# A change to a kernel

A Trainium2 kernel in Tile. Each change is traced through the code before it is run; then its result is given, and at the end why.

## The inputs

From the reference program:

~~~python
D_MODEL = 1024
BATCH = 1
SEQ = 256
DEPTH = 2
MLA_HEADS = 6
MLA_Q_RANK = 384
MLA_KV_RANK = 256
MLA_NOPE = 64
MLA_ROPE = 32
MLA_QK = MLA_NOPE + MLA_ROPE
MLA_V = 64
DIFF_HEADS = 4
DIFF_QK = 64
DIFF_V = 2 * DIFF_QK
GQA_HEADS = 6
GQA_KV_HEADS = 2
GQA_GROUP = GQA_HEADS // GQA_KV_HEADS
GQA_DIM = 64
GRID_W = 64
Q_BLOCK = 128
ROPE_THETA = 10000.0
EPS = 1e-6
FFN_HIDDEN = -(-(8 * D_MODEL) // (3 * 256)) * 256
IN_SIZES = [
    MLA_Q_RANK, MLA_KV_RANK, MLA_ROPE,
    DIFF_HEADS * 2 * DIFF_QK, DIFF_HEADS * 2 * DIFF_QK, DIFF_HEADS * DIFF_V,
    GQA_HEADS * GQA_DIM, GQA_KV_HEADS * GQA_DIM, GQA_KV_HEADS * GQA_DIM,
]
IN_WIDTH = sum(IN_SIZES)
IN_OFFSETS = [int(v) for v in np.cumsum(IN_SIZES)[:-1]]
MIX_WIDTH = MLA_HEADS * MLA_V + DIFF_HEADS * DIFF_V + GQA_HEADS * GQA_DIM
HEAD_DIM = 64
NA_HEADS = 8
NA_WIDTH = NA_HEADS * HEAD_DIM
NA_KH_MAX = 8
NA_KW = 16
NA_QCOLS = 16
NA_KCOLS = NA_QCOLS + NA_KW
SW_HEADS = 8
SW_KV_HEADS = 2
SW_WINDOW = 128
def setup_inputs(seed=0):
    out = dict(first_inputs(seed))
    for name, value in second_inputs(seed + 1).items():
        if name != "x":
            out[name + "_2"] = value
    return out
def setup_inputs(seed=0):
    import zlib
    import numpy as np
    out = dict(_drawn_inputs(seed))
    spreads = {}
    factors = {'mla_q_norm': 8.0,
     'mla_kv_norm': 8.0,
     'mla_q_gain': 8.0,
     'mla_k_gain': 8.0,
     'diff_q_gain': 4.109,
     'diff_k_gain': 3.832,
     'diff_out_gain': 4.325,
     'gqa_q_gain': 8.0,
     'gqa_k_gain': 8.0,
     'ffn_norm': 3.022,
     'emb_ln_g_2': 7.748,
     'emb_ln_b_2': 7.743,
     'b_gate_2': 34.288,
     'na_rpb_2': 8.0,
     'sw_sink_2': 64.0}
    for name, (base, spread) in spreads.items():
        noise = np.random.default_rng([zlib.crc32(name.encode()), seed]).standard_normal(out[name].shape)
        drawn = base * np.exp(spread * noise) if base else spread * noise
        out[name] = __import__('jax').numpy.asarray(drawn.astype(out[name].dtype))
    for name, factor in factors.items():
        out[name] = (out[name] * factor).astype(out[name].dtype)
    return out
~~~

## The kernel

This version passes the check below. Parts that the changes do not touch are left out, as marked.

~~~python
import math
from contextlib import ExitStack
import numpy as np
import concourse.bacc as bacc
import concourse.bass as bass
import concourse.tile as tile
from concourse import mybir
from concourse.bass_utils import run_bass_kernel_spmd
F32 = mybir.dt.float32
F32R = mybir.dt.float32r
I32 = mybir.dt.int32
AF = mybir.ActivationFunctionType
OP = mybir.AluOpType
AX = mybir.AxisListType.X
PSUM = bass.MemoryType.PSUM
D = 1024
L = 2
FF = 2816
FFE = 3584
NE = 8
EPS = 1e-6
LN_EPS = 1e-5
ALPHA = (2 * L) ** 0.25
NEG = -1e30
SLOTS = 128
# ... lines 26 to 47 left out
TABS = _o
CST_W = dict(ident=128, ltri=128, ones=128, iota=128, tie=64)
CST_O = {}
# ... lines 51 to 56 left out
UAHEAD = 9
W1 = (1.0, 0.75, 0.8, 1.0)
W2 = (1.12, 1.12)
class Feed:
    def __init__(self, nc, wsp, rings):
        self.nc, self.wsp, self.rings = nc, wsp, rings
        self.units, self.pieces = [], []
        self.raws, self.tiles = {}, {}
        self.nu = self.np = 0
    def plan(self, W, nk, c0, n, cap=1024, ring="r1", off=0):
# ... lines 67 to 70 left out
        for u in range(0, nk, kk):
            kn = min(kk, nk - u)
            self.units.append((W[u * 128:(u + kn) * 128, c0:c0 + n], kn, n, ring))
            for s in range(0, kn, sk):
                m = min(sk, kn - s)
                self.pieces.append((len(self.units) - 1, s, m, n))
                out.append((len(self.pieces) - 1, off + u + s, m))
        return out
    def load(self, upto):
        while self.nu < min(upto, len(self.units)):
            ap, kn, n, ring = self.units[self.nu]
            if ring not in self.rings:
                return
            raw = self.rings[ring].tile([128, kn, n], F32, name="raw", tag="raw")
            self.nc.sync.dma_start(raw, ap.rearrange("(k p) n -> p k n", p=128))
            self.raws[self.nu] = raw
            self.nu += 1
    def split(self, upto):
        while self.np < min(upto, len(self.pieces)):
            u, s, m, n = self.pieces[self.np]
            self.load(u + UAHEAD)
            if u not in self.raws:
                return
            raw = self.raws[u]
            hi = self.wsp.tile([128, m, n], F32R, name="whi", tag="whi")
            lo = self.wsp.tile([128, m, n], F32R, name="wlo", tag="wlo")
            self.nc.scalar.activation(hi, raw[:, s:s + m], AF.Copy)
            self.nc.vector.tensor_sub(lo, raw[:, s:s + m], hi.bitcast(F32))
# ... lines 99 to 103 left out
def drain(g):
    for _ in g:
        pass
class Fill:
    def __init__(self, gen):
        self.gen, self.spent, self.due, self.done, self.held = gen, 0.0, 0.0, set(), False
    def step(self):
# ... lines 111 to 115 left out
        if isinstance(c, str):
            self.done.add(c)
# ... lines 118 to 124 left out
        self.held = False
        self.due = max(self.due, self.spent)
    def drive(self, main, each):
        for _ in main:
# ... lines 129 to 131 left out
def build(tc, T, out, stop=None):
    with ExitStack() as ctx:
        _build(ctx, tc, T, out, stop)
def _build(ctx, tc, T, out, stop):
    nc = tc.nc
    V, S, P, G = nc.vector, nc.scalar, nc.tensor, nc.gpsimd
    cst = ctx.enter_context(tc.tile_pool(name="cst", bufs=1))
    ring = ctx.enter_context(tc.tile_pool(name="ring", bufs=5))
    wsp = ctx.enter_context(tc.tile_pool(name="wsp", bufs=5))
    sm = ctx.enter_context(tc.tile_pool(name="sm", bufs=4))
    rings = {"r1": ring}
    feed = Feed(nc, wsp, rings)
    X = cst.tile([128, 2, D], F32, name="X")
    xs = T["x"].rearrange("(t p) d -> p t d", p=128)
    nc.sync.dma_start(X[:, 0], xs[:, 0])
    cc = cst.tile([128, CSTS], F32, name="cc")
    S.dma_start(cc, T["cst"])
    nc.sync.dma_start(X[:, 1], xs[:, 1])
    C = {k: cc[:, CST_O[k]:CST_O[k] + w] for k, w in CST_W.items()}
    ident = C["ident"]
    cols = cst.tile([128, L, COLS], F32, name="cols")
    G.dma_start(cols, T["cols"])
    def col(l, k, i=0):
        o = COL_O[k] + i
        return cols[:, l, o:o + 1]
    def brow(dst, name, off, n):
        src = T[name]
        G.dma_start(dst, bass.AP(tensor=src.tensor, offset=src.offset + off, ap=[[0, 128], [1, n]]))
    rows = {}
    def row(l, k):
        return rows[l][:, ROW_O[k]:ROW_O[k] + ROW_W[k]]
    mhalf = cst.tile([128, 32], F32, name="mhalf")
    V.memset(mhalf, -0.5)
    def rsq(src, mul, add, name):
        shp = list(src.shape)
        n = int(np.prod(shp[1:]))
        t = sm.tile(shp, F32, name=name + "v", tag="rsqv")
        V.tensor_scalar(t, src, mul, add, op0=OP.mult, op1=OP.add)
        r = sm.tile(shp, F32, name=name, tag="rsqr")
        mh = mhalf[:, :n]
        if len(shp) == 3:
            mh = mh.rearrange("p (a b) -> p a b", a=shp[1])
        G.tensor_tensor(r, t, mh, op=OP.pow)
        return r
    def bc(ap, n):
        return ap[:, :, None].to_broadcast(list(ap.shape) + [n])
    def bc4(r, n):
        return r[:, :, :, None].to_broadcast(list(r.shape) + [n])
    def split_t(ps, hi, lo, g=None):
        if g is not None:
            S.activation(hi, ps, AF.Copy, scale=g)
            V.scalar_tensor_tensor(lo, ps, g, hi.bitcast(F32), op0=OP.mult, op1=OP.subtract)
        else:
# ... lines 185 to 196 stand in the diff
            return (act.tile([128, m, 256], F32R, name="th", tag="th", bufs=3),
                    act.tile([128, m, 256], F32R, name="tl", tag="tl", bufs=3))
        def xb_t(src, m, th, tl, t, g=None):
            ps = pp.tile([128, m, 128], F32, name="tps", tag="pp")
            for k in range(m):
                P.transpose(ps[:, k], src[:, k * 128:k * 128 + 128], ident)
            ts = slice(t * 128, t * 128 + 128)
            split_t(ps, th[:, :, ts], tl[:, :, ts], g)
        def xb(src, m, g=None):
            th, tl = tpair(m)
            for t in range(2):
                xb_t(src[:, t], m, th, tl, t, g)
            return th, tl
        def xgain(src, m, gain):
            th, tl = tpair(m)
            for k in range(m):
                ps = pp.tile([128, 256], F32, name="tps", tag="pp")
                for t in range(2):
                    P.transpose(ps[:, t * 128:t * 128 + 128], src[:, t, k * 128:k * 128 + 128], ident)
                split_t(ps, th[:, k], tl[:, k], gain(k))
            return th, tl
        def mm3(ps, xt, k, t, hi, lo, first, last):
            xh, xl = xt
            ts = slice(t * 128, t * 128 + 128)
            P.matmul(ps, xh[:, k, ts], hi, start=first, stop=False)
            P.matmul(ps, xh[:, k, ts], lo, start=False, stop=False)
            P.matmul(ps, xl[:, k, ts], hi, start=False, stop=last)
        def lin(xt, plan, n, evac, mid=None, at=8):
            nk = plan[-1][1] + plan[-1][2]
            cost = 6 * n / 2400
            ps = [pp.tile([128, n], F32, name="mmp", tag="pp") for _ in range(2)]
            if mid is None:
                for i, k0, m in plan:
                    hi, lo = feed.get(i)
                    for j in range(m):
                        k = k0 + j
                        for t in range(2):
                            mm3(ps[t], xt[k // 4], k % 4, t, hi[:, j], lo[:, j], k == 0, k == nk - 1)
# ... lines 235 to 238 left out
            for t in range(2):
                for i, k0, m in plan:
                    hi, lo = feed.get(i, plan[0][0] + 5)
                    for j in range(m):
# ... lines 243 to 245 left out
                        mm3(ps[t], xt()[k // 4], k % 4, t, hi[:, j], lo[:, j], k == 0, k == nk - 1)
# ... lines 247 to 250 left out
        def lin_t(xbs, plans, evac, mid=None, at=4, after=None, before=None):
            ps = [[pp.tile([128, 512], F32, name="mmp", tag="pp") for _ in range(2)] for _ in range(2)]
            nb = len(plans)
            def mm(i, xt, t, k, hi, lo, m):
                for j in range(2):
                    js = slice(j * 512, j * 512 + 512)
                    mm3(ps[j][t], xt, k, t, hi[:, 0, js], lo[:, 0, js], i == 0 and k == 0, i == nb - 1 and k == m - 1)
            nxt = xbs[0]()
            for i, plan in enumerate(plans):
                cur = nxt
                m = len(plan)
                if i < nb - 1 and not (i == 0 and mid):
                    for q, (p, k, _) in enumerate(plan):
                        hi, lo = feed.get(p)
# ... lines 265 to 270 left out
                for t in range(2):
                    for q, (p, k, _) in enumerate(plan):
                        hi, lo = feed.get(p, plan[0][0] + 5)
# ... lines 274 to 289 left out
        def headsq(src, nh, d, name):
            o = sm.tile([128, 2, nh], F32, name=name, tag="hssq")
            m = nh if nh * d <= 512 else nh // 2
            for h in range(0, nh, m):
                j = hd.tile([128, 2, m, d], F32, name="hsq", tag="big")
                S.activation(j, src[:, :, h:h + m], AF.Square)
                V.tensor_reduce(o[:, :, h:h + m], j, axis=AX, op=OP.add)
            return o
        class Norm:
            def __init__(self, i, gname=None, goff=0):
                self.i = i
                self.g = tok([128, D], "ng")
                self.r, self.xg, self.st = [None, None], [None, None], [None, None]
                if i is None:
                    brow(self.g, gname, goff, D)
                else:
                    self.b = tok([128, D], "nb_")
                    brow(self.g, "lnrows", i * 2 * D, D)
                    brow(self.b, "lnrows", (i * 2 + 1) * D, D)
            def part(self, t, j):
                js = slice(j * 512, j * 512 + 512)
                if self.i is None:
                    if j == 0:
                        self.xg[t] = tok([128, D], "xg")
                        self.st[t] = sm.tile([128, 2], F32, name="xss", tag="xss")
                    V.tensor_mul(self.xg[t][:, js], X[:, t, js], self.g[:, js])
                    junk = hd.tile([128, 512], F32, name="junk", tag="big")
                    S.activation(junk, X[:, t, js], AF.Square, accum_out=self.st[t][:, j:j + 1])
                else:
                    if j == 0:
                        self.st[t] = sm.tile([128, 2, 6], F32, name="st", bufs=2)
                    V.bn_stats(self.st[t][:, j], X[:, t, js])
            def norm(self, t):
                if self.i is None:
                    o = sm.tile([128, 1], F32, name="xs1", tag="xs1")
                    V.tensor_add(o, self.st[t][:, 0:1], self.st[t][:, 1:2])
                    self.r[t] = rsq(o, 1.0 / D, EPS, "rx")
                    return
                mv = sm.tile([128, 2], F32, name="mv", bufs=2)
                V.bn_aggr(mv, self.st[t])
                r = rsq(mv[:, 1:2], 1.0, LN_EPS, "lnr")
                for j in range(2):
                    js = slice(j * 512, j * 512 + 512)
                    V.scalar_tensor_tensor(X[:, t, js], X[:, t, js], mv[:, 0:1], self.g[:, js],
                                           op0=OP.subtract, op1=OP.mult)
                for j in range(2):
                    js = slice(j * 512, j * 512 + 512)
                    V.scalar_tensor_tensor(X[:, t, js], X[:, t, js], r, self.b[:, js], op0=OP.mult, op1=OP.add)
            def xpose(self, t):
                if t == 0:
                    self.xt = [tpair(4), tpair(4)]
                src = X[:, t] if self.i is not None else self.xg[t]
                for b in range(2):
                    xb_t(src[:, b * 512:b * 512 + 512], 4, *self.xt[b], t)
            def resid(self, j, t, ps):
                js = slice(j * 512, j * 512 + 512)
                V.tensor_add(X[:, t, js], ps, X[:, t, js])
                self.part(t, j)
            def resid2(self, j, t, ps):
                js = slice(j * 512, j * 512 + 512)
                V.scalar_tensor_tensor(X[:, t, js], X[:, t, js], ALPHA, ps, op0=OP.mult, op1=OP.add)
                self.part(t, j)
        def qkT(q, k=None, kcol=None):
            ps = pp.tile([128, 2, 256], F32, name="qtp", tag="pp")
            srcs = [q] if k is None else [q, k]
            n, w = len(srcs), q(0).shape[-1]
# ... lines 356 to 366 left out
        def scores(q, qi, k, ki, rows_):
            sp = pp.tile([128, 2, 256], F32, name="sps", tag="pp")
            for t in range(2):
                ts = slice(t * 128, t * 128 + 128)
# ... lines 371 to 374 left out
        def softmax_e(sp, sc):
            mx = sm.tile([128, 2], F32, name="mx")
# ... lines 377 to 380 left out
            den = sm.tile([128, 2], F32, name="den")
# ... lines 382 to 387 left out
        def softmax_b(sp, bias, sink=None):
            e = hd.tile([128, 2, 258], F32, name="E2", tag="E", bufs=4)
            mx = sm.tile([128, 2], F32, name="mx")
# ... lines 391 to 398 left out
            den = sm.tile([128, 2], F32, name="den")
# ... lines 400 to 456 left out
        def rope(dst, src, tbl, nh, ng, f, pair=False):
# ... lines 458 to 515 left out
        PM = plan_moe(feed, T)
        def ffn(N, plan, M, evac, rstd):
            h = [tok([128, 2, n], "h") for _, n in FC]
            up, down = plan
            def hb(k0, m):
                th, tl = tpair(m)
                for t in range(2):
# ... lines 523 to 526 left out
                    ts = slice(t * 128, t * 128 + 128)
# ... lines 528 to 530 left out
            for ci, (c0, n) in enumerate(FC):
# ... lines 532 to 539 left out
                if ci == 0:
                    drain(lin(lambda: N.xt, up[ci][0], n, evg, lambda: N.xpose(1), 4 if rstd else 8))
                else:
                    drain(lin(N.xt, up[ci][0], n, evg))
                if ci == len(FC) - 1:
                    x0 = xbs[0]()
                drain(lin(N.xt, up[ci][1], n, evu))
            drain(lin_t([lambda: x0] + xbs[1:], down, evac, after=M.norm, before=lambda: M.xpose(0)))
# ... lines 548 to 550 left out
        def layer1(l, N):
# ... lines 552 to 562 left out
            def small():
                lv = row(l, "lam").rearrange("p (a b d) -> p a b d", a=2, b=2)
                lp = sm.tile([128, 2, 64], F32, name="lp", bufs=1)
                V.tensor_mul(lp, lv[:, :, 0], lv[:, :, 1])
                ls = sm.tile([128, 2], F32, name="ls", bufs=1)
                V.tensor_reduce(ls, lp, axis=AX, op=OP.add)
                le = sm.tile([128, 2], F32, name="le", bufs=1)
                S.activation(le, ls, AF.Exp)
                V.tensor_sub(nlam, le[:, 1:2], le[:, 0:1])
                V.tensor_scalar(nlam, nlam, 1.0, -linit, op0=OP.mult, op1=OP.add)
                V.tensor_mul(mcol, col(l, "gq"), col(l, "gk"))
                V.tensor_scalar(dcol, col(l, "dout"), 1.0 - linit, None, op0=OP.mult)
# ... lines 575 to 581 left out
            drain(lin(lambda: N.xt, p["gq"], 384, ev(gq), lambda: N.xpose(1), 4 if l else 8))
            drain(lin(N.xt, p["gkv"], 256, ev(gkv)))
# ... lines 584 to 594 left out
            drain(lin(N.xt, p["cq"], 384, ev(cq)))
# ... lines 596 to 620 left out
            st = {}
# ... lines 622 to 691 left out
            def msm(h):
                return lambda o: softmax_e(scores(o, 0, o, 1, slice(0, 96)), st["sq"][h // 3][:, :, h % 3])
# ... lines 694 to 697 left out
            oss = sm.tile([128, 2, 4], F32, name="oss", bufs=1)
            def dqk(h):
                hs = slice(h * 128, h * 128 + 128)
                return lambda: qkT(lambda t: st["dq"][:, t, hs], lambda t: st["dk"][:, t, hs])
            def dsm(h):
                def f(o):
                    es = [softmax_e(scores(o, 0, o, 1, slice(m * 64, m * 64 + 64)),
                                    st["sdq"][:, :, h * 2 + m]) for m in range(2)]
                    (e0, r0), (e1, r1) = es
                    c1_ = sm.tile([128, 2], F32, name="c1_")
                    V.tensor_scalar(c1_, r1, nlam, None, op0=OP.mult)
                    for t in range(2):
                        V.tensor_scalar(e0[:, t], e0[:, t], r0[:, t:t + 1], None, op0=OP.mult)
                        V.scalar_tensor_tensor(e0[:, t], e1[:, t], c1_[:, t:t + 1], e0[:, t], op0=OP.mult, op1=OP.add)
                    return e0, None
                return f
            def dfin(h):
                mh = mixb[:, :, h * 128:h * 128 + 128]
                def f(o, _):
                    j = hd.tile([128, 2, 128], F32, name="oj", tag="PT")
                    for t in range(2):
                        S.activation(j[:, t], o[:, t], AF.Square, accum_out=oss[:, t, h:h + 1])
                    S.activation(mh, o, AF.Copy)
                    ro = rsq(oss[:, :, h], 1.0 / 128, EPS, "ro")
                    V.tensor_mul(mh, mh, bc(ro, 128))
                return f
            heads = [Head(dqk(h), dsm(h), lambda k, h=h: st["dv"][:, k, h * 128:h * 128 + 128], 128, dfin(h))
# ... lines 725 to 729 left out
            M = st["M"] = Norm(None, "ffn", l * D)
            drain(st["wo"])
            return M
        def mixer(l, N):
            p = P2[l]
            def evs(dst, sc=1.0):
                def f(t, ps):
                    S.activation(dst[:, t], ps, AF.Copy, scale=sc)
                return f
            sq = tok([128, 2, 4, 2, 64], "sqp")
            def evq(t, ps):
                S.activation(sq[:, t].rearrange("p i v d -> p v i d"), ps.rearrange("p (v i d) -> p v i d", v=2, i=4),
                             AF.Copy, scale=0.125)
            skv = tk2([128, 2, 256], "skv")
            nq, nk = tok([128, 2, 512], "nq"), tok([128, 2, 512], "nk")
            drain(lin(lambda: N.xt, p["sq"], 512, evq, lambda: N.xpose(1)))
            drain(lin(N.xt, p["skv"], 256, evs(skv)))
            swm = tk2([128, 2, 256], "swm")
            G.dma_start(swm, T["swm"])
            skr = act.tile([128, 2, 2, 64], F32, name="skr", tag="gkr")
            V.tensor_copy(skr, skv[:, :, :128].rearrange("p t (h d) -> p t h d", h=2))
            for src, nh in ((sq.rearrange("p t i v d -> p t (i v) d"), 8), (skr, 2)):
                a = src[:, :, :, :16]
                t1 = hd.tile([128, 2, nh, 16], F32, name="pr1", tag="big")
                t2 = hd.tile([128, 2, nh, 16], F32, name="pr2", tag="big")
                V.tensor_mul(t1, a, TB["sc"][:, :, None].to_broadcast([128, 2, nh, 16]))
                for hf in range(2):
                    V.tensor_mul(t2[:, :, :, hf * 8:hf * 8 + 8], src[:, :, :, 8 - hf * 8:16 - hf * 8],
                                 TB["ss"][:, :, None, hf * 8:hf * 8 + 8].to_broadcast([128, 2, nh, 8]))
                V.tensor_add(a, t1, t2)
            mixn, mixs = tok([128, 2, 512], "mixn"), tok([128, 2, 512], "mixs")
            gts = []
            def gates(c):
                bg = tk2([128, 512], "bg")
                brow(bg, "b_gate_2", l * 2048 + c * 512, 512)
                gt = tok([128, 2, 512], "gt")
                gts.append(gt)
                yield from lin(N.xt, p["g"][c], 512, lambda t, ps: V.tensor_add(gt[:, t], ps, bg))
            bx = {}
            def fill1():
                yield from lin(N.xt, p["nq"], 512, evs(nq, 0.125))
                yield from lin(N.xt, p["nk"], 512, evs(nk))
                yield "na"
                yield from lin(N.xt, p["nv"], 512, evs(nv))
# ... lines 774 to 781 left out
            for _ in range(3):
# ... lines 783 to 785 left out
            def fin(dst):
                return lambda o, rs: V.tensor_mul(dst, o, bc(rs, dst.shape[-1]))
            def sqk(i, v):
                def f():
                    if kT[0] is None:
                        kT[0] = qkT(lambda t: skr[:, t].rearrange("p h d -> p (h d)"))
                    if v == 0:
                        kT.append(qkT(lambda t: sq[:, t, i].rearrange("p v d -> p (v d)")))
                    return kT[-1]
                return f
            def ssm(h, v):
                return lambda o: softmax_b(scores(o, 0, kT[0], 0, slice(v * 64, v * 64 + 64)), swm,
                                           sink[:, l, h:h + 1])
# ... lines 799 to 801 left out
            nv = tok([128, 2, 512], "nv")
            fill.drive(pipe.run(heads), W2[0])
            qk = {}
            def nqk(pr, v):
                def f():
                    if v == 0:
                        ps_ = slice(pr * 128, pr * 128 + 128)
                        qk[pr] = qkT(lambda t: nq[:, t, ps_], lambda t: nk[:, t, ps_])
                    bias = hd.tile([128, 2, 256], F32, name="nab", tag="nab")
                    G.dma_start(bias, T["nab"][l, pr * 2 + v].rearrange("(t p) k -> p t k", p=128))
                    return qk[pr], bias
                return f
            def nsm(v):
                return lambda o: softmax_b(scores(o[0], 0, o[0], 1, slice(v * 64, v * 64 + 64)), o[1])
# ... lines 816 to 818 left out
            fill.until("na")
            fill.drive(pipe.run(heads[:4]), W2[1])
            fill.until("|nv")
            fill.drive(pipe.run(heads[4:]), W2[1])
            fill.drive(pipe.flush(), W2[1])
            while fill.step():
                pass
            for c in range(2, 4):
                S.activation(gts[c], gts[c], AF.Sigmoid)
            def ev_s(j, t, ps):
                V.tensor_mul(gts[2 + j][:, t], gts[2 + j][:, t], ps)
            def ev_n(j, t, ps):
                V.tensor_mul(gts[j][:, t], gts[j][:, t], ps)
                V.tensor_add(gts[j][:, t], gts[j][:, t], gts[2 + j][:, t])
            g = lin_t([lambda: bx["s"]], p["bs"], ev_s)
            for i, _ in enumerate(g):
                if i == 1:
                    bx["n"] = xb(mixn, 4)
                    if l == L - 1:
                        c2.close()
                        open_ring2()
                    for c in range(2):
                        S.activation(gts[c], gts[c], AF.Sigmoid)
            ut = [tpair(4) for _ in range(2)]
            def ux(b, t):
                xb_t(gts[b][:, t], 4, *ut[b], t)
            drain(lin_t([lambda: bx["n"]], p["bn"], ev_n, before=lambda: ux(0, 0)))
            def second():
                ux(1, 0)
                ux(1, 1)
                return ut[1]
            M = Norm(1 + 2 * l)
            drain(lin_t([lambda: ut[0], second], p["out"], M.resid2, mid=lambda: ux(0, 1), at=2, after=M.norm,
                        before=lambda: M.xpose(0)))
            return M
# ... lines 854 to 860 stand in the diff
        TB = {k: tab[:, :, TAB_O[k]:TAB_O[k] + w] for k, w in TAB_W.items()}
        sink = cst.tile([128, L, 8], F32, name="sink")
        brow(sink, "sink", 0, L * 8)
        for t in range(2):
            for j in range(2):
                N.part(t, j)
            N.norm(t)
        N.xpose(0)
        for l in range(L):
            M = layer1(l, N)
            N = Norm(None, "attn", D) if l == 0 else Norm(0)
            ffn(M, P1[l]["ffn"], N, N.resid, True)
            if stop == f"a{l}":
                return emit()
        if stop == "emb":
            N.xpose(1)
            return emit()
        for l in range(L):
            M = mixer(l, N)
            if stop == f"m{l}":
                M.xpose(1)
                return emit()
            if l == 0:
                N = Norm(2)
                ffn(M, P2[0]["ffn"], N, N.resid2, False)
# ... lines 886 to 942 stand in the diff
    Wg, Wu, Wd = T["moe_w_gate_2"], T["moe_w_up_2"], T["moe_w_down_2"]
    plans = {}
    n0 = len(feed.units)
# ... lines 946 to 952 stand in the diff
        plans["d", e, c] = plan(Wd[e, c * 512:c * 512 + 512], 4, 0, D)
    for i, (e, c) in enumerate(ORDER):
        plans["u", e, c] = [plan(W[e], 8, c * 512, 512) for W in (Wg, Wu)]
        if i:
# ... lines 957 to 1005 stand in the diff
                for t in range(2):
                    P.transpose(ps[:, j, t * 128:t * 128 + 128], Gm[:, t, j].bitcast(F32), ident)
            S.activation(GT, ps, AF.Copy)
            cs = mo.tile([128, 2], F32, name="cs", bufs=2)
            ps = pp.tile([128, 2], F32, name="csp", tag="pp")
            for j in range(2):
                for t in range(2):
                    P.matmul(ps[:, j:j + 1], Gm[:, t, j].bitcast(F32), comb[:, t, e0 + j:e0 + j + 1],
                             start=t == 0, stop=t == 1)
            V.tensor_copy(cs, ps)
            return xg, GT, cs
        disp = {}
# ... lines 1018 to 1024 stand in the diff
                for p, k0, m in plans["u", e, c][i]:
                    hi, lo = feed.get(p)
                    for j in range(m):
                        k = k0 + j
                        a, b = (x[k // 4][:, k % 4, o:o + SLOTS] for x in xg)
                        P.matmul(ps[:, i], a, hi[:, j], start=k == 0, stop=False)
                        P.matmul(ps[:, i], a, lo[:, j], start=False, stop=False)
                        P.matmul(ps[:, i], b, hi[:, j], start=False, stop=k == 7)
            sg = mo.tile([128, 512], F32, name="sg", bufs=2)
            S.activation(sg, ps[:, 0], AF.Silu)
            V.tensor_mul(sg, ps[:, 1], sg)
            return sg
        dn = {}
        def down(e, c, h):
            tp = pp.tile([128, 4, 128], F32, name="htp", tag="pp")
            for k in range(4):
                P.transpose(tp[:, k], h[:, k * 128:k * 128 + 128], ident)
            hh = mo.tile([128, 4, 128], F32R, name="hh", bufs=2)
            hl = mo.tile([128, 4, 128], F32R, name="hl", bufs=2)
            split_t(tp, hh, hl)
            if c == 0:
                dn[e] = dnp.tile([128, 2, 512], F32, name="dn")
            for p, k, _ in plans["d", e, c]:
                hi, lo = feed.get(p)
                st, sp = c == 0 and k == 0, c == NC - 1 and k == 3
                for j in range(2):
                    js = slice(j * 512, j * 512 + 512)
                    P.matmul(dn[e][:, j], hh[:, k], hi[:, 0, js], start=st, stop=False)
                    P.matmul(dn[e][:, j], hh[:, k], lo[:, 0, js], start=False, stop=False)
                    P.matmul(dn[e][:, j], hl[:, k], hi[:, 0, js], start=False, stop=sp)
            if c == NC - 1:
                _, GT, cs = disp[e // 2]
                yh = feed.wsp.tile([128, 2, 512], F32R, name="whi", tag="whi")
                yl = feed.wsp.tile([128, 2, 512], F32R, name="wlo", tag="wlo")
                for j in range(2):
                    split_t(dn[e][:, j], yh[:, j], yl[:, j], cs[:, e % 2:e % 2 + 1])
                for t in range(2):
                    g = GT[:, e % 2, t * 128:t * 128 + 128]
                    for j in range(2):
                        ps = pp.tile([128, 512], F32, name="yp", tag="pp")
                        P.matmul(ps, g, yh[:, j], start=True, stop=False)
                        P.matmul(ps, g, yl[:, j], start=False, stop=True)
                        V.tensor_add(Y[:, t, j * 512:j * 512 + 512], Y[:, t, j * 512:j * 512 + 512], ps)
# ... lines 1068 to 1100 stand in the diff
    c, s = np.cos(ang).astype(np.float32), np.sin(ang).astype(np.float32)
    return np.concatenate([c, c], 1), np.concatenate([-s, s], 1)
def _constants():
    p = np.arange(256)
    mc, ms = _rope_tab(p, 32, 10000.0)
    dc, ds = _rope_tab(p, 64, 10000.0)
    rc, rs = _rope_tab(p // 64, 32, 10000.0)
    cc, cs = _rope_tab(p % 64, 32, 10000.0)
    sc, ss = _rope_tab(p, 16, 500000.0)
    tab = np.concatenate([mc, ms, dc, ds, rc, cc, rs, cs, sc, ss], 1).astype(np.float32)
    tab = np.ascontiguousarray(tab.reshape(2, 128, TABS).transpose(1, 0, 2))
    i = np.arange(128)
    e = np.arange(NE)
    tie = np.broadcast_to((e[None, :] < e[:, None]).reshape(1, 64), (128, 64))
    cst = np.concatenate([np.eye(128), (i[:, None] < i[None, :]), np.ones((128, 128)),
                          np.broadcast_to(i[None], (128, 128)), tie], 1).astype(np.float32)
    q, k = p[:, None], p[None, :]
    swm = np.where(np.abs(q - k) <= 128, 0.0, NEG).astype(np.float32)
    swm = np.ascontiguousarray(swm.reshape(2, 128, 256).transpose(1, 0, 2))
    return tab, cst, swm
def _swap(a, f):
    n = a.shape[-1]
    return a.reshape(a.shape[:-1] + (n // (2 * f), 2, f))[..., ::-1, :].reshape(a.shape)
def _colmajor(a):
    n = a.shape[-1]
    m = -(-n // 128)
    b = np.zeros(a.shape[:-1] + (m * 128,), np.float32)
    b[..., :n] = a
    return np.moveaxis(b.reshape(a.shape[:-1] + (m, 128)), -1, 0)
def prepare(I):
    I = {k: np.asarray(v) for k, v in I.items()}
    tab, cst, swm = _constants()
    A = {}
    mq, mk = I["mla_q_gain"][:, 64:], I["mla_k_gain"][:, 64:]
    A["rows"] = np.concatenate([
        mq, _swap(mq, 16), mk, _swap(mk, 16),
# ... lines 1137 to 1139 left out
    A["sink"] = I["sw_sink_2"]
    pad = np.ones((L, 64), np.float32)
# ... lines 1142 to 1147 left out
    for l in range(L):
        lns += [(I["ln1_g_2"][l], I["ln1_b_2"][l]), (I["ln2_g_2"][l], I["ln2_b_2"][l])]
    A["lnrows"] = np.stack([np.stack(g) for g in lns])
# ... lines 1151 to 1154 left out
    st = np.clip(c - 8, 0, 48)
    ok = (c[None, :] >= st[:, None]) & (c[None, :] < st[:, None] + 16)
    A["nab"] = np.where(ok, I["na_rpb_2"][:, :, dr, dc], np.float32(NEG)).astype(np.float32)
    A["tab"], A["cst"], A["swm"] = tab, cst, swm
# ... lines 1159 to 1162 left out
    for k in ("ffn_w_gate_2", "ffn_w_up_2", "ffn_w_down_2", "moe_router_2", "moe_w_gate_2", "moe_w_up_2",
# ... lines 1164 to 1166 left out
def kernel(**inputs):
    A = prepare(inputs)
    nc = bacc.Bacc("TRN2", target_bir_lowering=False, num_devices=1)
    T = {k: nc.dram_tensor(f"{k}_dram", a.shape, mybir.dt.from_np(a.dtype), kind="ExternalInput").ap()
         for k, a in A.items()}
    out = nc.dram_tensor("out_0_dram", (256, D), F32, kind="ExternalOutput").ap()
    with tile.TileContext(nc) as tc:
        build(tc, T, out)
    res = run_bass_kernel_spmd(nc, [{f"{k}_dram": a for k, a in A.items()}], core_ids=[0])
    return res.results[0]["out_0_dram"].reshape(1, 256, D)
~~~

## The check

Each version is built for the chip and then run in the instruction-level simulator with its race detector on. The run must end, and the outputs must be finite and agree with the reference within bounds. A version can fail by a data race, a semaphore race, a deadlock, NaN or inf, wrong values, a read of memory that it has not written, or a refusal by the build. The simulator fills memory that was never written with NaN and refuses most reads of bytes that still belong to an earlier tile. Tile gives a tile its slot at its first write; tiles of one tag take their slots in the order in which the code first writes them, while other ready work may be reordered; a deadlock over slots is found when the kernel is built.

## Change 1, to the kernel above

~~~diff
--- before.py
+++ after.py
@@ -185,12 +185,14 @@
             S.activation(hi, ps, AF.Copy)
             V.tensor_sub(lo, ps, hi.bitcast(F32))
     with ExitStack() as c1:
-        act = c1.enter_context(tc.tile_pool(name="act", bufs=1))
+        tokp = c1.enter_context(tc.tile_pool(name="tokp", bufs=11))
+        c3 = c1.enter_context(ExitStack())
+        act = c3.enter_context(tc.tile_pool(name="act", bufs=1))
         c2 = c1.enter_context(ExitStack())
         hd = c2.enter_context(tc.tile_pool(name="hd", bufs=3, side="right"))
-        pp = c1.enter_context(tc.tile_pool(name="pp", bufs=8, space=PSUM))
+        pp = c3.enter_context(tc.tile_pool(name="pp", bufs=8, space=PSUM))
         def tok(shape, name):
-            return act.tile(shape, F32, name=name, tag="tok", bufs=11)
+            return tokp.tile(shape, F32, name=name, tag="tok")
         def tk2(shape, name):
             return act.tile(shape, F32, name=name, tag="tk2", bufs=5)
         def tpair(m):
@@ -854,7 +856,10 @@
         def emit():
             G.dma_start(out.rearrange("(t p) d -> p t d", p=128), X)
         def open_ring2():
-            rings["r2"] = ctx.enter_context(tc.tile_pool(name="ring2", bufs=5, side="right"))
+            rings["r2"] = c1.enter_context(tc.tile_pool(name="ring2", bufs=5, side="right"))
+        wr = cst.tile([128, 8, NE], F32, name="wr")
+        G.dma_start(wr, T["moe_router_2"].rearrange("(k p) e -> p k e", p=128))
+        C["wr"] = wr
         N = Norm(None, "attn", 0)
         tab = cst.tile([128, 2, TABS], F32, name="tab")
         G.dma_start(tab, T["tab"])
@@ -886,57 +891,7 @@
                 if stop == "b0":
                     N.xpose(1)
                     return emit()
-        M.xpose(1)
-        R = route(tc, nc, T, M.xt, C, cst, pp)
-    moe(ctx, tc, nc, T, out, X, R, C, sm, feed, split_t, rsq, PM)
-def route(tc, nc, T, xt, C, mo, pp):
-    V, S, P = nc.vector, nc.scalar, nc.tensor
-    wr = mo.tile([128, 8, NE], F32, name="wr")
-    S.dma_start(wr, T["moe_router_2"].rearrange("(k p) e -> p k e", p=128))
-    lp = pp.tile([128, 2, NE], F32, name="lgp", tag="pp")
-    for t in range(2):
-        ts = slice(t * 128, t * 128 + 128)
-        for k in range(8):
-            P.matmul(lp[:, t], xt[k // 4][0][:, k % 4, ts].bitcast(F32), wr[:, k], start=k == 0, stop=False)
-            P.matmul(lp[:, t], xt[k // 4][1][:, k % 4, ts].bitcast(F32), wr[:, k], start=False, stop=k == 7)
-    lg = mo.tile([128, 2, NE], F32, name="lg")
-    V.tensor_copy(lg, lp)
-    rank = mo.tile([128, 2, NE], F32, name="rank")
-    for t in range(2):
-        cmp = mo.tile([128, NE, NE], F32, name="cmp")
-        eq = mo.tile([128, NE, NE], F32, name="eq")
-        other = lg[:, t][:, None].to_broadcast([128, NE, NE])
-        mine = lg[:, t][:, :, None].to_broadcast([128, NE, NE])
-        V.tensor_tensor(cmp, other, mine, op=OP.is_gt)
-        V.tensor_tensor(eq, other, mine, op=OP.is_equal)
-        V.tensor_mul(eq, eq, C["tie"].rearrange("p (a b) -> p a b", a=NE))
-        V.tensor_add(cmp, cmp, eq)
-        V.tensor_reduce(rank[:, t], cmp, axis=AX, op=OP.add)
-    sel = mo.tile([128, 2, NE], F32, name="sel")
-    V.tensor_scalar(sel, rank, 1.5, None, op0=OP.is_lt)
-    mx = mo.tile([128, 2], F32, name="lmx")
-    V.tensor_reduce(mx, lg, axis=AX, op=OP.max)
-    comb = mo.tile([128, 2, NE], F32, name="comb")
-    V.tensor_sub(comb, lg, mx[:, :, None].to_broadcast([128, 2, NE]))
-    S.activation(comb, comb, AF.Exp)
-    V.tensor_mul(comb, comb, sel)
-    den = mo.tile([128, 2], F32, name="lden")
-    V.tensor_reduce(den, comb, axis=AX, op=OP.add)
-    V.reciprocal(den, den)
-    V.tensor_mul(comb, comb, den[:, :, None].to_broadcast([128, 2, NE]))
-    cp = pp.tile([128, 3, NE], F32, name="cntp", tag="pp")
-    P.matmul(cp[:, 0], C["ltri"], sel[:, 0], start=True, stop=True)
-    P.matmul(cp[:, 1], C["ones"], sel[:, 0], start=True, stop=False)
-    P.matmul(cp[:, 1], C["ltri"], sel[:, 1], start=False, stop=True)
-    P.matmul(cp[:, 2], C["ones"], sel[:, 0], start=True, stop=False)
-    P.matmul(cp[:, 2], C["ones"], sel[:, 1], start=False, stop=True)
-    pos = mo.tile([128, 3, NE], F32, name="pos")
-    V.tensor_copy(pos, cp)
-    cmax = mo.tile([128, 1], F32, name="cmax")
-    V.tensor_reduce(cmax, pos[:, 2], axis=AX, op=OP.max)
-    cmi = mo.tile([128, 1], I32, name="cmi")
-    V.tensor_copy(cmi, cmax)
-    return sel, comb, pos, cmi
+        moe(c1, c3, tc, T, out, X, M, C, cst, sm, tokp, tk2, act, pp, feed, split_t, rsq, PM)
 NC = FFE // 512
 ORDER = [(e, c) for e in range(NE) for c in range(NC)]
 def plan_moe(feed, T):
@@ -946,7 +901,7 @@
     def plan(W, nk, c0, n):
         out = []
         for k in range(0, nk, 2048 // n):
-            ring = "r2" if (len(feed.units) - n0) % 9 < 5 else "r3"
+            ring = "r2" if (len(feed.units) - n0) % 7 < 5 else "r3"
             out += feed.plan(W[k * 128:], 2048 // n, c0, n, 2048, ring, k)
         return out
     def down(e, c):
@@ -957,49 +912,113 @@
             down(*ORDER[i - 1])
     down(*ORDER[-1])
     return plans
-def moe(ctx, tc, nc, T, out, X, R, C, sm, feed, split_t, rsq, plans):
+def moe(ctx, c3, tc, T, out, X, M, C, cst, sm, tokp, tk2, act, pp, feed, split_t, rsq, plans):
+    nc = tc.nc
     V, S, P, G = nc.vector, nc.scalar, nc.tensor, nc.gpsimd
     ident = C["ident"]
-    sel, comb, pos, cmi = R
-    ring3 = ctx.enter_context(tc.tile_pool(name="ring3", bufs=4))
-    feed.rings["r3"] = ring3
+    def small(shape, name):
+        return cst.tile(shape, F32, name=name)
+    wh = cst.tile([128, 8, NE], F32R, name="wh")
+    wl = cst.tile([128, 8, NE], F32R, name="wl")
+    split_t(C["wr"], wh, wl)
+    Xs = [[tokp.tile([128, D], F32R, name="xs", tag="tok") for _ in range(2)] for _ in range(2)]
+    M.xpose(1)
+    for t in range(2):
+        S.activation(Xs[0][t], X[:, t], AF.Copy)
+    lt = pp.tile([NE, 256], F32, name="lgt", tag="pp")
+    for k in range(8):
+        xh, xl = (x[:, k % 4] for x in M.xt[k // 4])
+        P.matmul(lt, wh[:, k], xh, start=k == 0, stop=False)
+        P.matmul(lt, wh[:, k], xl, start=False, stop=False)
+        P.matmul(lt, wl[:, k], xh, start=False, stop=k == 7)
+    for t in range(2):
+        V.tensor_sub(Xs[1][t], X[:, t], Xs[0][t].bitcast(F32))
+    ls = cst.tile([NE, 256], F32, name="lgs")
+    S.activation(ls, lt, AF.Copy)
+    lp = pp.tile([128, 2, NE], F32, name="lgp", tag="pp")
+    for t in range(2):
+        P.transpose(lp[:, t], ls[:, t * 128:t * 128 + 128], ident[:NE, :NE])
+    lg = small([128, 2, NE], "lg")
+    V.tensor_copy(lg, lp)
+    cmp, eq = (tk2([128, 2, NE, NE], n) for n in ("cmp", "eq"))
+    other = lg[:, :, None, :].to_broadcast([128, 2, NE, NE])
+    mine = lg[:, :, :, None].to_broadcast([128, 2, NE, NE])
+    V.tensor_tensor(cmp, other, mine, op=OP.is_gt)
+    V.tensor_tensor(eq, other, mine, op=OP.is_equal)
+    V.tensor_mul(eq, eq, C["tie"].rearrange("p (a b) -> p a b", a=NE)[:, None].to_broadcast([128, 2, NE, NE]))
+    V.tensor_add(cmp, cmp, eq)
+    rank = small([128, 2, NE], "rank")
+    V.tensor_reduce(rank, cmp, axis=AX, op=OP.add)
+    sel = small([128, 2, NE], "sel")
+    V.tensor_scalar(sel, rank, 1.5, None, op0=OP.is_lt)
+    cp = pp.tile([128, 3, NE], F32, name="cntp", tag="pp")
+    P.matmul(cp[:, 0], C["ltri"], sel[:, 0], start=True, stop=True)
+    P.matmul(cp[:, 1], C["ones"], sel[:, 0], start=True, stop=False)
+    P.matmul(cp[:, 1], C["ltri"], sel[:, 1], start=False, stop=True)
+    P.matmul(cp[:, 2], C["ones"], sel[:, 0], start=True, stop=False)
+    P.matmul(cp[:, 2], C["ones"], sel[:, 1], start=False, stop=True)
+    pos = small([128, 3, NE], "pos")
+    V.tensor_copy(pos, cp)
+    comb = small([128, 2, NE], "comb")
+    cmi = cst.tile([128, 1], I32, name="cmi")
+    Y = X
+    def weights():
+        mx = small([128, 2], "lmx")
+        V.tensor_reduce(mx, lg, axis=AX, op=OP.max)
+        V.tensor_sub(comb, lg, mx[:, :, None].to_broadcast([128, 2, NE]))
+        S.activation(comb, comb, AF.Exp)
+        V.tensor_mul(comb, comb, sel)
+        den = small([128, 2], "lden")
+        V.tensor_reduce(den, comb, axis=AX, op=OP.add)
+        V.reciprocal(den, den)
+        V.tensor_mul(comb, comb, den[:, :, None].to_broadcast([128, 2, NE]))
+        cmax = small([128, 1], "cmax")
+        V.tensor_reduce(cmax, pos[:, 2], axis=AX, op=OP.max)
+        V.tensor_copy(cmi, cmax)
+        for t in range(2):
+            S.activation(Y[:, t], X[:, t], AF.Copy, scale=ALPHA)
     ring = feed.rings["r1"]
+    def onehot(Gm, e0, iota):
+        for j in range(2):
+            e = e0 + j
+            for t in range(2):
+                V.tensor_scalar(Gm[:, t, j], iota, pos[:, t, e:e + 1], sel[:, t, e:e + 1],
+                                op0=OP.is_equal, op1=OP.mult)
+    def gather(e0, Gm, pp):
+        pool, tag = (ring, "raw") if e0 % 4 else (tokp, "tok")
+        xg = [[pool.tile([128, 4, 2 * SLOTS], F32R, name="xg", tag=tag) for _ in range(2)] for _ in range(2)]
+        for i in range(2):
+            for k in range(0, 8, 2):
+                ps = pp.tile([128, 2, 256], F32, name="xgp", tag="pp")
+                for j in range(2):
+                    for t in range(2):
+                        P.matmul(ps[:, j], Xs[i][t][:, (k + j) * 128:(k + j) * 128 + 128],
+                                 Gm[:, t].rearrange("p e s -> p (e s)"), start=t == 0, stop=t == 1)
+                dst = xg[i][k // 4][:, k % 4:k % 4 + 2]
+                if k % 4:
+                    V.tensor_copy(dst, ps)
+                else:
+                    S.activation(dst, ps, AF.Copy)
+        return xg
+    Gm = act.tile([128, 2, 2, SLOTS], F32R, name="Gm", tag="tk2", bufs=5)
+    onehot(Gm, 0, C["iota"])
+    first = [gather(0, Gm, pp)]
+    c3.close()
+    feed.rings["r3"] = ctx.enter_context(tc.tile_pool(name="ring3", bufs=2))
+    feed.load(feed.nu + UAHEAD)
     mo = ctx.enter_context(tc.tile_pool(name="mo", bufs=1))
     gu = ctx.enter_context(tc.tile_pool(name="gu", bufs=2, space=PSUM))
     dnp = ctx.enter_context(tc.tile_pool(name="dnp", bufs=1, space=PSUM))
     pp = ctx.enter_context(tc.tile_pool(name="pp2", bufs=2, space=PSUM))
-    Xh = mo.tile([128, 2, D], F32R, name="Xh")
-    Xl = mo.tile([128, 2, D], F32R, name="Xl")
-    for t in range(2):
-        S.activation(Xh[:, t], X[:, t], AF.Copy)
-        V.tensor_sub(Xl[:, t], X[:, t], Xh[:, t].bitcast(F32))
-    Y = X
-    for t in range(2):
-        V.tensor_scalar(Y[:, t], X[:, t], ALPHA, None, op0=OP.mult)
     def experts(base):
         iota = C["iota"]
         if base:
             iota = mo.tile([128, SLOTS], F32, name="iota2")
             V.tensor_scalar(iota, C["iota"], float(base), None, op0=OP.add)
-        def dispatch(e0):
+        def dispatch(e0, got=None):
             Gm = mo.tile([128, 2, 2, SLOTS], F32R, name="Gm")
-            for j in range(2):
-                e = e0 + j
-                for t in range(2):
-                    V.tensor_scalar(Gm[:, t, j], iota, pos[:, t, e:e + 1], sel[:, t, e:e + 1],
-                                    op0=OP.is_equal, op1=OP.mult)
-            if e0 % 4:
-                xg = [[ring.tile([128, 4, 2 * SLOTS], F32R, name="xg", tag="raw") for _ in range(2)] for _ in range(2)]
-            else:
-                xg = [[mo.tile([128, 4, 2 * SLOTS], F32R, name="xg", bufs=4) for _ in range(2)] for _ in range(2)]
-            for src, dst, eng in ((Xh, xg[0], 0), (Xl, xg[1], 1)):
-                for k in range(0, 8, 2):
-                    ps = pp.tile([128, 2, 256], F32, name="xgp", tag="pp")
-                    for j in range(2):
-                        for t in range(2):
-                            P.matmul(ps[:, j], src[:, t, (k + j) * 128:(k + j) * 128 + 128],
-                                     Gm[:, t].rearrange("p e s -> p (e s)"), start=t == 0, stop=t == 1)
-                    S.activation(dst[k // 4][:, k % 4:k % 4 + 2], ps, AF.Copy)
+            onehot(Gm, e0, iota)
+            xg = got or gather(e0, Gm, pp)
             GT = mo.tile([128, 2, 256], F32R, name="GT", bufs=2)
             ps = pp.tile([128, 2, 256], F32, name="gtp", tag="pp")
             for j in range(2):
@@ -1018,7 +1037,7 @@
         if base:
             plans.update(plan_moe(feed, T))
         def up(e, c):
-            xg, _, _ = disp[e // 2]
+            xg = disp[e // 2][0]
             o = (e % 2) * SLOTS
             ps = gu.tile([128, 2, 512], F32, name="gup")
             for i in range(2):
@@ -1068,33 +1087,42 @@
         pend = None
         for e, c in ORDER:
             if e == 0 and c == 0:
-                disp[0] = dispatch(0)
+                disp[0] = dispatch(0) if base else (first[0],)
             if e % 2 and c == NC - 2 and e < NE - 1:
                 disp[e // 2 + 1] = dispatch(e + 1)
             h = up(e, c)
+            if not base and e == 0 and c == 0:
+                weights()
+                disp[0] = dispatch(0, first.pop())
             if pend is not None:
                 down(*pend)
             pend = (e, c, h)
+        if not base:
+            for j in range(2):
+                gb.append(mo.tile([128, D], F32, name="gb") if j else tokp.tile([128, D], F32, name="gb", tag="tok"))
+                src = T["lnrows"]
+                S.dma_start(gb[j], bass.AP(tensor=src.tensor, offset=src.offset + (8 + j) * D,
+                                           ap=[[0, 128], [1, D]]))
         down(*pend)
+    gb = []
     experts(0)
     rv = nc.values_load(cmi[0:1, 0:1], min_val=0, max_val=256)
     with tc.If(rv > SLOTS):
         experts(SLOTS)
-    mv = sm.tile([128, 2, 2], F32, name="mv", bufs=2)
     for t in range(2):
         st = sm.tile([128, 2, 6], F32, name="st", bufs=2)
         for j in range(2):
             V.bn_stats(st[:, j], Y[:, t, j * 512:j * 512 + 512])
-        V.bn_aggr(mv[:, t], st)
-    r = rsq(mv[:, :, 1], 1.0, LN_EPS, "lnr")
-    gb = mo.tile([128, 2, D], F32, name="gb2", tag="Xh")
-    src = T["lnrows"]
-    S.dma_start(gb, bass.AP(tensor=src.tensor, offset=src.offset + 4 * 2 * D, ap=[[0, 128], [1, 2 * D]]))
-    for t in range(2):
-        V.tensor_scalar(Y[:, t], Y[:, t], mv[:, t, 0:1], r[:, t:t + 1], op0=OP.subtract, op1=OP.mult)
-        V.tensor_mul(Y[:, t], Y[:, t], gb[:, 0])
-        V.tensor_add(Y[:, t], Y[:, t], gb[:, 1])
-        nc.sync.dma_start(out[t * 128:t * 128 + 128], Y[:, t])
+        mv = sm.tile([128, 2], F32, name="mv", bufs=2)
+        V.bn_aggr(mv, st)
+        r = rsq(mv[:, 1:2], 1.0, LN_EPS, "lnr")
+        for j in range(2):
+            js = slice(j * 512, j * 512 + 512)
+            V.scalar_tensor_tensor(Y[:, t, js], Y[:, t, js], mv[:, 0:1], gb[0][:, js], op0=OP.subtract, op1=OP.mult)
+        for j in range(2):
+            js = slice(j * 512, j * 512 + 512)
+            V.scalar_tensor_tensor(Y[:, t, js], Y[:, t, js], r, gb[1][:, js], op0=OP.mult, op1=OP.add)
+            nc.sync.dma_start(out[t * 128:t * 128 + 128, js], Y[:, t, js])
 def _rope_tab(pos, dim, theta):
     inv = (1.0 / (np.float32(theta) ** (np.arange(0, dim, 2, dtype=np.float32) / np.float32(dim)))).astype(np.float32)
     ang = pos.astype(np.float32)[:, None] * inv[None, :]
~~~

### Trace

1. Hunks in order.
- Pools: `tokp` (bufs=11) takes tag `tok` out of `act`; `act` and `pp` move to `c3`, opened before `c2`.
- `ring2` moves to `c1`; `wr` is loaded early by GpSimd into `cst`.
- `route` is removed; `moe` is called inside `c1`.
- Ring split becomes 5 `r2` / 2 `r3` out of 7.
- `moe` head: `wh`, `wl`, four `Xs` tiles in `tok`, logits as `lt` [8,256], transposes, rank, `weights()`, `onehot`, `gather`, `c3.close()`, `ring3` bufs=2, extra `feed.load`.
- `dispatch` takes `got`; `up` reads `disp[..][0]`.
- Expert loop: `weights()` after the first `up`; `gb` tiles; final norm per token tile.

2. Pool order. Left SBUF: `tokp`, then `act`; `c3.close()` frees `pp` and `act` with `tokp` still open, and `act` is the last opened on that side. `hd` and `ring2` are `side="right"`; `c2.close()` runs before `open_ring2()`. At exit `c1` unwinds `pp2`, `dnp`, `gu`, `mo`, `ring3`, `ring2`, then `tokp`. PSUM after the close: `gu` 2×2 banks, `dnp` 2, `pp2` 2×1, total 8, with `pp` gone. Stack order holds.

3. SBUF. Before the close, `tok` only changes pool, and `cst` gains about 2 KiB (`wh`, `wl` 256 B each, `lgs` 1 KiB, `cmp`/`eq` leave). The `act` total is in omitted lines, so no sum there. After the close, per partition: `ring` 5×4=20 KiB, `wsp` 40, `ring2` 5×8=40, `X` 8, `cc` 576×4=2304 B, `tab` 2×288×4=2304 B, so about 113 KiB plus `cols`, `sm` and the rest. Old additions: `ring3` 32, `Xh`+`Xl` 16, `xg` 16, so 64. New: `ring3` 16, `tokp` 44, `gb` 4, so 64. Equal.

4. Router matmuls. `wh[:, k]` is [128,8] F32R stationary, `xh` is [128,256] F32R moving, `lt` is [8,256] fp32, 1 KiB in one bank on partitions 0 to 7. `start` is set at k=0 on the first of three matmuls only; 24 matmuls form one group. `M.xt[k//4]` is the pair (th, tl), token half 0 written by `M.xpose(0)`, half 1 by `M.xpose(1)` at the head of `moe`. The sum is wh·xh + wh·xl + wl·xh, the scheme of `mm3`. Is M=8 legal for float32r? The Trainium skill, "PSUM — Partial Sum Buffer", says such matmuls force the full column group, yet only the written quadrants are cleared; the output starts at partition 0 of a tile that owns its bank. On a minimum width the Trainium skill does not say. This stays a small build risk.

5. Logit transposes. `ls[:, t*128:...]` is [8,128], with `ident[:8,:8]`, giving `lp[:, t]` [128,8]. Nothing accumulates, and the data of `lp[:, 0]` stays when the second clears the bits. `lg` is [token, t, expert] as before. `cmp`, `eq` are [128,2,8,8], three free dims; `tie` broadcasts over t; the reduce over X gives [128,2,8]. The ranking is unchanged.

6. `X` against `Y = X`. `Xs[0][t]` and `Xs[1][t]` read `X` at the head; `weights()` scales `X` by ALPHA later in trace order, so Tile orders the write behind those reads. It is called once, under `not base and e == 0 and c == 0`. The first add into `Y` is in `down(0, 6)`, after it. `comb` is first read in `dispatch(0, first.pop())`, one line after `weights()`; `cmi` is read after `experts(0)`. `up(0,0)` reads `(first[0],)[0]`, the `xg`; `down(0,6)` unpacks the three-tuple that has replaced it by then.

7. `gather`. `xg[i][k//4][:, k%4:k%4+2]`: k=0 writes [0] 0:2 on ScalarE, k=2 [0] 2:4 on VectorE, k=4 [1] 0:2, k=6 [1] 2:4. All of each tile is written before `up` reads it. Groups j=0 and j=1 share a bank but run one after the other, each starting at t=0. New: `V.tensor_copy(dst, ps)` with an F32R output from PSUM; `V.tensor_sub(lo, ps, ...)` in `split_t` has the same engine, source and output dtype, a 4-byte write to SBUF. Its VectorE neighbours start at partition 0.

8. `tok` slots, 11 of 4 KiB. At `moe` entry `M.g`, `M.b` and the `gts` have had their last reads (`M.norm`, `ux`, `ev_n`). Live: 4 `Xs` for the whole expert phase, 4 `xg` for e0=0, read until `up(1,6)`. `dispatch(2)` at (1,5) uses `ring`. `dispatch(4)` at (3,5) takes four `tok`: e0=0 is released, so 8 live. `dispatch(6)` uses `ring`. `gb[0]` adds one: 9 at most. Inside the `If`: `Xs` 4, `gb[0]` 1, `xg` 4 for e0=0, then 4 for e0=4 after the first four are released: 9. No cycle over slots. `gb[0]` is written outside the `If` and read after it, so it holds its slot on both branches.

9. `mo` `Gm`, one slot. The first `Gm` is in `act`, last read by the first `gather` before `c3.close()`. `dispatch(0, got)` rebuilds it in `mo` for `GT` and `cs`; each is finished within its dispatch. `GT`, `cs` have bufs=2: pair 0 lives to `down(1,6)`, pair 1 is made at (1,5), pair 2 at (3,5). Two suffice.

10. Weight rings. Each unit is 2048 floats; per (e,c): gate 2 units, up 2, down 2. Units 0 to 4 go to `r2`, 5 and 6 to `r3`, 7 to 11 to `r2`; slots total 7 while `UAHEAD` is 9. Does that deadlock? Unit 7 waits on the sync queue for unit 0's release, which needs only the splits of unit 0 and `wsp` slots, freed by matmuls on earlier pieces. Loads are traced in unit order and consumed in that order, so of the sync DMAs a blocked load has only later loads and the final stores behind it. Before `ring3` exists, `load` returns at unit 5; `feed.load(nu + 9)` then issues 5 to 13, unit 12 waiting for unit 5. `up(0,0)` needs units 0 to 3, already issued. The `gb` DMAs use the ScalarE queue with free slots. `yh`, `yl` share `wsp`, written in trace order. `feed.get` is omitted. The chain closes as a stall.

11. `ring3`, `mo` and the PSUM pools reuse bytes of `act` and `pp`. Every tile read after the close lies in `tokp`, `cst`, `sm`, `ring` or `wsp`: `xg`, `Xs`, `pos`, `sel`, `lg`. `tk2`, `act` and `M.xt` are not used again; `dispatch` passes the rebound `pp`, which is `pp2`.

12. Final norm. `gb[0]` is offset 8·D, `gb[1]` 9·D, matching the old `4*2*D` with two rows. Result: ((Y−mean)·g)·r + b, the form of `Norm.norm`. `mv` [128,2] bufs=2 fits its tag. Four stores cover 256×1024, each after its last write. The `gb` list is bound before `experts(0)` is called.

13. Weighing. No fault was traced. Logit rounding changes slightly, which could flip only a near tie. The riskiest new access is the `xg` from the first `gather`, read after `c3.close()`; `(tokp, "tok")` for e0=0 closes it. Residual risks are a build refusal on the 8-column float32r matmul or space, and the 7-slot ring. The forecast is a pass.

Verdict before the run: it passes the check (chance of passing: 72 in 100).

### Result

The version deadlocked.

~~~text
DeadlockException: Deadlock detected!
Tile xg_20502 (needed by I-20494, BassTileConditionalBlock from kernel.py::1110) is waiting for a slot of tag 'tok' of pool 'tokp' (bufs=11); only 5 of that tag's slots are held (by gb_20413, xs_11792, xs_11793, xs_11794, xs_11795), but this control-flow block can't start until as many are free as its body uses.
If the tiles on a line above must be live at the same time, raise bufs= for their tag or give some of them another tag.
  line 1201, in kernel: with tile.TileContext(nc) as tc:
~~~

## Trying a fix

The message says that the `If` block needs more `tok` slots than are free: of 11, `gb` and the four `Xs` tiles hold 5, since all are live across the block, so 6 are free. The body is `experts(SLOTS)`. Its `gather` makes four `xg` tiles in `tokp` at `e0` 0 and four more at 4, 8 tiles. Step 8 counted the tiles live at once, 9; the block needs its body's slots free before it starts, and 5 + 8 is 13. The line `pool, tag = ... else (tokp, "tok")` set it off: the old `xg` had a tag of its own with 4 slots. A repair must bring the body to at most 6 tiles. Moving `gb` alone leaves 7 free, and two more slots cost 8 KiB. Rewriting pair 0's tiles for `e0` 4 needs 4 slots and no space.

~~~diff
--- before.py
+++ after.py
@@ -985,7 +985,7 @@
                 V.tensor_scalar(Gm[:, t, j], iota, pos[:, t, e:e + 1], sel[:, t, e:e + 1],
                                 op0=OP.is_equal, op1=OP.mult)
-    def gather(e0, Gm, pp):
+    def gather(e0, Gm, pp, xg=None):
         pool, tag = (ring, "raw") if e0 % 4 else (tokp, "tok")
-        xg = [[pool.tile([128, 4, 2 * SLOTS], F32R, name="xg", tag=tag) for _ in range(2)] for _ in range(2)]
+        xg = xg or [[pool.tile([128, 4, 2 * SLOTS], F32R, name="xg", tag=tag) for _ in range(2)] for _ in range(2)]
         for i in range(2):
             for k in range(0, 8, 2):
@@ -1019,5 +1019,5 @@
             Gm = mo.tile([128, 2, 2, SLOTS], F32R, name="Gm")
             onehot(Gm, e0, iota)
-            xg = got or gather(e0, Gm, pp)
+            xg = got or gather(e0, Gm, pp, disp[0][0] if base and e0 == 4 else None)
             GT = mo.tile([128, 2, 256], F32R, name="GT", bufs=2)
             ps = pp.tile([128, 2, 256], F32, name="gtp", tag="pp")
~~~

The body now makes four `tok` tiles against 6 free slots. At `e0` 4 the writes to pair 0's tiles follow their last reads in `up(1, 6)`, traced earlier, and Tile orders them; pair 0 is not read again. No byte of SBUF is added. `raw` is still used by more tiles than it has slots in the body, as in the passing kernel. What remains is a second fault that the build had not reached, such as the 8-column float32r matmul or the seven-slot weight rings. Chance of passing: 80 in 100.

The patched version passed the check.

The pass confirms that the body's `tok` demand was the fault and that four tiles fit 6 free slots; the patched version was not run on a chip. The patch cures the fault and gives up fresh slots for the `xg` of `e0` 4 in the body. "bring the body to at most 6 tiles" is not shown: eight `xg` ran through `bufs=4` before, so the tile count alone is not the demand, and the sum 13 is not shown either. Moving `gb[0]` to `mo` would leave 7 free.

## Why change 1 failed

The reason is in the message: this conditional block "can't start until as many are free as its body uses". A tile that stays held across the block takes from those slots, even where the body never touches it.

The demand itself is not printed. With eight `xg` tiles in the body it exceeded 6; with four it does not. It is not simply the tile count, since the passing kernel put eight `xg` of the body through `bufs=4` of `mo`.

What protected these lines before the change was that tag: only `xg` used it, and those of `experts(0)` had had their last reads when the block was due. No tile held one of its slots across the block.

On a chip. The build stops while the instructions are being ordered, so no program exists and nothing reaches a chip.

The trace in hindsight. Step 8 went wrong: "Inside the `If`: `Xs` 4, `gb[0]` 1, `xg` 4 for e0=0, then 4 for e0=4 after the first four are released: 9. No cycle over slots." The count of live tiles is right. The step assumed without checking that a conditional block needs only its peak of live tiles, as straight-line code does.

It even noted that `gb[0]` "holds its slot on both branches", and did not compare the slots left free with the eight `xg` tiles of the body. Step 13 should have carried that as an open risk.

Step 3 miscounts `tab`: the widths in `_constants` sum to 352, so it is 2×352×4 = 2816 B, not 2304 B. The total stays near 113 KiB. Step 11 leaves `ring2` out of its list, though the weight tiles loaded into it before the close are read after it; that pool stays open too, so its conclusion stands. Step 3 also puts the gain of `cst` at about 2 KiB; `wh`, `wl` and `lgs` add 1536 B, and `cmp` and `eq` take 512 B away, so the net gain is 1 KiB. The pass showed no second fault.

To carry over. When a change makes tiles inside a `tc.If` body share a tag with tiles that live across the block, subtract the held slots from `bufs` at block entry, and do not take the body's peak of live tiles as its demand on the rest: here the peak of the body's own `tok` tiles was 4, and 6 free slots were too few. Flag every tile of that tag that is written before the block and read in it or after it; one that the body never touches is the easiest to miss.
